# A change to a kernel

A Trainium2 kernel in raw Bass. Each change is traced through the code before it is run; then its result is given, and at the end why.

## The inputs

From the reference program:

~~~python
D_MODEL = 1024
BATCH = 1
SEQ = 512
DEPTH = 2
GRID_W = 64
CTX_LEN = 256
N_MIXERS = 2
N_ATTN_LAYERS = (DEPTH + N_MIXERS - 1) // N_MIXERS
N_RET_LAYERS = DEPTH // N_MIXERS
HEAD_DIM = 64
N_HEADS = D_MODEL // HEAD_DIM
N_KV_HEADS = N_HEADS // 4
GQA_GROUP = N_HEADS // N_KV_HEADS
WINDOW = 128
ATTN_BLOCK = 128
ATTN_PROJ = (N_HEADS + 2 * N_KV_HEADS) * HEAD_DIM
RET_HEADS = D_MODEL // 256
RET_QK_DIM = D_MODEL // RET_HEADS
RET_V_DIM = 2 * D_MODEL // RET_HEADS
RET_VWIDTH = 2 * D_MODEL
RET_CHUNK = 128
RET_PROJ = 2 * D_MODEL + 2 * RET_VWIDTH
D_FF = -(-8 * D_MODEL // (3 * 256)) * 256
ROPE_BASE = 10000.0
EPS = 1e-6
NEG_INF = -1e30
N_GROUPS = 4
GROUP_W = D_MODEL // N_GROUPS
HEADS = 4
HEAD_DIM_2 = GROUP_W // HEADS
CHUNK = 128
DIFF_QK = HEAD_DIM_2 // 2
ROT_HALF = DIFF_QK // 2
ROPE_THETA = 10000.0
Q_BLOCK = 128
D_FF_2 = 2816
G_AU, G_AV, G_BX, G_BB, G_BC, G_CF, G_DQ, G_DK, G_DV = range(9)
IN_COLS = 9 * GROUP_W
KV_COL0 = G_DK * GROUP_W
def setup_inputs(seed=0):
    out = dict(first_inputs(seed))
    for name, value in second_inputs(seed + 1).items():
        if name != "x":
            out[name + "_2"] = value
    return out
def setup_inputs(seed=0):
    import zlib
    import numpy as np
    out = dict(_drawn_inputs(seed))
    spreads = {}
    factors = {'norm1_g': 6.986,
     'norm2_g': 5.839,
     'attn_q_norm': 8.0,
     'attn_k_norm': 8.0,
     'attn_sink': 8.0,
     'ret_gn_g': 8.0,
     'norm1_g_2': 5.331,
     'norm2_g_2': 26.606,
     'gmlp_bs_2': 64.0,
     'lambda_q1_2': 41.89,
     'lambda_k1_2': 5.937,
     'lambda_q2_2': 119.643,
     'lambda_k2_2': 8.0,
     'subln_g_2': 200.0,
     'final_g_2': 23.787,
     'gmlp_ws_2': 2.704}
    for name, (base, spread) in spreads.items():
        noise = np.random.default_rng([zlib.crc32(name.encode()), seed]).standard_normal(out[name].shape)
        drawn = base * np.exp(spread * noise) if base else spread * noise
        out[name] = jnp.asarray(drawn.astype(out[name].dtype))
    for name, factor in factors.items():
        out[name] = (out[name] * factor).astype(out[name].dtype)
    return out
~~~

## The kernel

This version passes the check below. Parts that the changes do not touch are left out, as marked.

~~~python
from contextlib import ExitStack
import concourse.bass as bass
from concourse import mybir
import numpy as np
ALU = mybir.AluOpType
ACT = mybir.ActivationFunctionType
F32 = mybir.dt.float32
F32R = mybir.dt.float32r
BF16 = mybir.dt.bfloat16
AX = mybir.AxisListType.X
P = 128
D = 1024
KT = D // P
S = 512
L = 256
T = S + L
FF = 2816
FT = FF // P
CH = 2
FC = FT // CH
NV = 6 * D // P
NA = 6 * D // 512
A0 = 4
# ... lines 24 to 26 left out
ALL = ((0, S, 0), (S, T, 1))
IMG = ((0, S, 0),)
# ... lines 29 to 34 left out
        self.nc, self.ctx, self.values, self.final = nc, ctx, values, final
# ... lines 36 to 41 left out
    def up(self, name, event, by=1):
        h = self.handle(name)
        self.n[name] += by
        self.values[name, event] = self.n[name]
        return h, by
# ... lines 47 to 50 left out
    units, first = [], {}
    def add(key, tensor, indices, n):
        first[key] = len(units)
        units.extend((tensor, i, n) for i in indices)
    def ffn(l):
        for ch in range(CH):
# ... lines 57 to 68 left out
class Memory:
    def __init__(self, nc, ctx):
        self.nc, self.top = nc, (nc.sbuf_base + 63) // 64 * 64
        t = self.tile
        self.X = t("X", [P, KT, T])
        self.HH = t("HH", [P, KT, T], F32R)
        self.HI6 = self.top - 8 * T
        self.HL = t("HL", [P, KT, T], F32R)
# ... lines 77 to 80 left out
        self.WH = [t(f"WH{s}", [P, DUNIT], F32R) for s in range(2)]
        self.WL = [t(f"WL{s}", [P, DUNIT], F32R) for s in range(2)]
        self.MOD = t("MOD", [P, 4, NV, 2])
        self.SCL = t("SCL", [P, 4, 2, KT, 2])
# ... lines 85 to 89 left out
        self.ONE = t("ONE", [P, P])
# ... lines 91 to 93 left out
        self.FG = t("FG", [P, KT])
        self.PS = [ctx.enter_context(nc.psum_tensor(f"PS{b}", [P, 1024], F32)) for b in range(4)]
# ... lines 96 to 99 left out
        self.top = stage
        self.attention()
        self.top = stage
        self.feed_forward()
        self.top = stage
        self.retention()
        self.top = stage
# ... lines 107 to 116 left out
        for i, at in enumerate(FIRST_ADA):
            self.top = at
            self.AR0.append(self.tile(f"AR0{i}", [P, 4, 512]))
        self.top = FIRST_ADA[1] + 4 * 2048
        self.EV0 = self.tile("EV0", [P, 512])
    def feed_forward(self):
        t = self.tile
        self.WK = [t(f"WK{i}", [P, T]) for i in range(3)]
        top = self.top
        self.DH = t("DH", [P, FC, T], F32R)
        self.DL = t("DL", [P, FC, T], F32R)
        self.AT = [t(f"AT{i}", [P, D]) for i in range(3)]
        self.CB = t("CB", [P, 2, D])
        self.top = top
# ... lines 131 to 136 stand in the diff
        self.aK = t("aK", [P, 4, 2, T], F32R)
        self.aV = t("aV", [P, 8, L])
        QS0 = t("aQS0", [P, 16, P], F32R)
        top = self.top
# ... lines 141 to 150 left out
        self.top = top
# ... lines 152 to 161 left out
        top = self.top
# ... lines 163 to 180 left out
        self.top = top
        self.rO = t("rO", [P, 4, S])
        self.rSQ = t("rSQ", [P, 4, S])
        self.top = top + 16 * S + 16 * T
        self.rYH = t("rYH", [P, 4, S], F32R)
        self.rYL = t("rYL", [P, 4, S], F32R)
        self.top = top + 16 * S + 16 * T + 24 * S
        self.rDS = t("rDS", [P, NU])[:, :]
        self.rTMP = t("rTMP", [P, NU])[:, :]
    def mixers(self):
        t = self.tile
        Z = self.top
# ... lines 193 to 213 left out
        top = self.top
# ... lines 215 to 218 left out
        self.top = top
# ... lines 220 to 223 left out
        for i, at in enumerate((Z + 8 * T, Z + 24 * T, self.HI6)):
            self.top = at
            self.CN.append(t(f"CN{i + 1}", [P, 2, S]))
def bank(ps, m):
    return ps[m // 2][:, 512 * (m % 2):512 * (m % 2) + 512]
def flat(t, a, b):
# ... lines 230 to 235 stand in the diff
    return bank(ps, V_PLACES[m // 2])[:, L * (m % 2):L * (m % 2) + L]
# ... lines 237 to 255 left out
    for at, k in enumerate(tiles):
# ... lines 257 to 264 left out
    at, v = {}, 0
    for ch in range(CH):
# ... lines 267 to 274 left out
def tensor_program(PE, M, on, FIRST):
    PS, HH, HL, WH, WL = M.PS, M.HH, M.HL, M.WH, M.WL
    def product(u, dst, src, nk, segs, after=None, ready=None, between=None):
        PE.wait_ge(*on("w_lo", u))
        if after:
            PE.wait_ge(*on(*after))
        hi, lo = src
        for k in range(nk):
            if between:
                between(k)
            if ready:
                PE.wait_ge(*on(ready[0], (*ready[1:], k)))
            for i, (w, h) in enumerate(((WH, hi), (WH, lo), (WL, hi))):
                for a, b, _ in segs:
                    mm = PE.matmul(dst[:, a:b], w[u % 2][:, k * P:(k + 1) * P], h[:, k, a:b],
                                   start=(k == 0 and i == 0), stop=(k == nk - 1 and i == 2))
        mm.then_inc(*on.up("product", u))
    def product_tiles(u, dst, tiles, segs):
        for k in tiles:
            for i, (w, h) in enumerate(((WH, HH), (WH, HL), (WL, HH))):
                for a, b, _ in segs:
                    mm = PE.matmul(dst[:, a:b], w[u % 2][:, k * P:(k + 1) * P], h[:, k, a:b],
# ... lines 297 to 302 stand in the diff
        for k in range(KT):
            if between:
                between(k)
            PE.wait_ge(*on(ready[0], (*ready[1:], k)))
            for v in range(2):
                for i, (w, h) in enumerate(((WH, HH), (WH, HL), (WL, HH))):
                    for a, b, _ in segs:
                        mm = PE.matmul(dst[v][:, a:b], w[(u + v) % 2][:, k * P:(k + 1) * P], h[:, k, a:b],
# ... lines 311 to 317 stand in the diff
                between(at)
            k, m = (at // len(tiles), tiles[at % len(tiles)]) if ready else (at % nk, tiles[at // nk])
            if ready and m == tiles[0]:
                PE.wait_ge(*on(ready[0], (*ready[1:], k0 + k)))
            for i, (h, w) in enumerate(((HH, WH), (HH, WL), (HL, WH))):
                mm = PE.matmul(dst(m), h[:, k0 + k, m * P:(m + 1) * P], w[u % 2][:, k * width:(k + 1) * width],
                               start=(first and k == 0 and i == 0 and not (paired and m % 2)),
# ... lines 325 to 331 stand in the diff
            if half == 0 and before is not None:
# ... lines 333 to 336 left out
            mm.then_inc(*on.up("ada_sum", (l, nb, half)))
    def ada_turn(l, nb, ev):
# ... lines 339 to 341 left out
                           start=True, stop=True)
# ... lines 343 to 362 stand in the diff
        for ch in range(CH):
            up, down = FIRST["up", l, ch], FIRST["down", l, ch]
            for j in range(FC):
# ... lines 366 to 368 left out
                elif ch:
                    free = ("x_down", (l, 0, KT - 2)), ("x_down", (l, 0, KT - 1))
# ... lines 371 to 384 stand in the diff
        def square_sum(p):
# ... lines 386 to 390 left out
        def beside(p, at, squares_at, turn_at):
            if at == squares_at and p != 1:
# ... lines 393 to 399 stand in the diff
                    lambda k: beside(last, k, 3 if p == 3 else 2, 5))
# ... lines 401 to 403 left out
        for half in range(2):
# ... lines 405 to 408 left out
        for step in range(HEADS + LAG + 2):
# ... lines 410 to 451 left out
    def retention():
        for h in range(4):
# ... lines 454 to 460 stand in the diff
                product(u + 1, PS[3], (HH, HL), KT, ALL)
            product(u + 2, bank(PS, 0), (HH, HL), KT, IMG, out(2))
# ... lines 463 to 491 left out
            def variance():
                if h == 0:
                    PE.wait_ge(*on("step", "rON"))
# ... lines 495 to 501 stand in the diff
                if n < 2:
                    PE.wait_ge(*on("r_gated", (h, n)))
                for at in range(8):
# ... lines 505 to 507 left out
                    for i, (wt, y) in enumerate(((WH, M.rYH), (WH, M.rYL), (WL, M.rYH))):
                        col = (v * 4 + k) * P
# ... lines 510 to 525 stand in the diff
                for t in (1, 0):
# ... lines 527 to 580 left out
        for step in range(len(heads) + 3):
# ... lines 582 to 629 left out
    for nb in range(A0):
# ... lines 631 to 651 stand in the diff
    def refill(u):
        if u >= len(UNITS):
            return
        n = UNITS[u][2]
        AC.wait_ge(*on(f"load{u % 2}", u))
        if u > 1:
            AC.wait_ge(*on("product", u - 2))
        AC.activation(M.WH[u % 2][:, 0:n], M.WR[u % 2][:, 0:n], COPY).then_inc(*on.up("w_hi", u))
# ... lines 660 to 664 left out
    def rsqrt(tag, dst, var, tmp, ready):
        AC.wait_ge(*on(*ready))
        AC.activation(dst, var, ACT.Abs_reciprocal_sqrt, bias=M.EPSC[:, 0:1]).then_inc(*on.up("rsqrt", tag))
        AC.wait_ge(*on("rsqrt", tag))
        AC.activation(tmp, dst, SQUARE, scale=0.5 ** 0.5).then_inc(*on.up("rsqrt_half", tag))
    def square(tag, k, n):
        AC.activation(M.WK[k % 2][:, 0:n], X[:, k, 0:n], SQUARE).then_inc(*on.up("squared", (tag, k)))
    def squares(tag, n, tiles):
        for k in tiles:
# ... lines 674 to 704 stand in the diff
                AC.wait_ge(*on("square_summed", (tag, m - 2)))
            square(tag, m, n)
    def feed_forward(l, ada, tag):
# ... lines 708 to 713 left out
        for ch in range(CH):
            up, down = FIRST["up", l, ch], FIRST["down", l, ch]
            for j in range(FC):
# ... lines 717 to 723 left out
                else:
                    AC.activation(SG[:, 0:n], PS[0][:, 0:n], COPY, scale=M.CW[:, l - 2, jj, 1:2]).then_inc(*on.up("conv_mid", (l, jj)))
                    AC.wait_ge(*on("gate_taken_conv", (l, jj)))
                    AC.activation(SG[:, 0:n], SG[:, 0:n], ACT.Silu).then_inc(*on.up("gate_silu", (l, jj)))
# ... lines 728 to 736 stand in the diff
                    if m > 1:
                        AC.wait_ge(*on("square_summed", (tag, m - 2)))
                    square(tag, m, ns)
    def attention():
        u = FIRST["qkv"]
        def key_high(half):
            src = M.aQ[:, 6 + half, :]
# ... lines 744 to 787 left out
        for step in range(HEADS + LAG + 4):
# ... lines 789 to 812 left out
    def retention():
        for h in range(4):
            u = FIRST["ret"] + 16 * h
            def high(what, a, dst):
                AC.wait_ge(*on("r_half", (h, what, a)))
                AC.activation(dst[:, a, 0:S], M.rST[a][:, :], COPY).then_inc(*on.up("r_hi", (h, what, a)))
# ... lines 819 to 856 left out
            for e in range(4):
                AC.wait_ge(*on("r_values", (h, e)))
                AC.activation(M.rSQ[:, e, :], bank(PS, RS_BANKS[e]), SQUARE).then_inc(*on.up("r_squared", (h, e)))
# ... lines 860 to 862 left out
            AC.activation(M.rG[:, 3, :], bank(PS, 2), ACT.Silu).then_inc(*on.up("r_gate", (h, 3)))
# ... lines 864 to 870 stand in the diff
                    for k in (2 * n, 2 * n + 1):
                        if k > 1:
                            AC.wait_ge(*on("square_summed", ("1b", k - 2)))
                        square("1b", k, S)
    def mixers(l):
        segs = segments(l)
        n, nt = segs[-1][1], segs[-1][1] // P
# ... lines 878 to 912 left out
        def high(t, zt):
            AC.wait_ge(*on("product", u + 17))
            AC.wait_ge(*(on("sconv", (l, t - 2)) if t > 1 else on("mix_gated", (l, 0))))
            AC.activation(HH[:, t, 0:n], Z[:, zt, 0:n], COPY).then_inc(*on.up("mix_hi", (l, t)))
# ... lines 917 to 937 left out
        for step in range(len(heads) + 3):
# ... lines 939 to 978 left out
    AC.activation(M.LT[0], M.LT[1], EXP, scale=-1.0).then_inc(*on.up("decay_exp", 0))
# ... lines 980 to 982 left out
# ... lines 983 to 1012 stand in the diff
        if u >= len(UNITS):
            return
        n = UNITS[u][2]
        VE.wait_ge(*on("w_hi", u))
        VE.tensor_tensor(M.WL[u % 2][:, 0:n], M.WR[u % 2][:, 0:n], M.WH[u % 2][:, 0:n].bitcast(F32),
                         ALU.subtract).then_inc(*on.up("w_lo", u))
# ... lines 1019 to 1021 left out
    def ada_finish(l, part, v0, v1):
        VE.wait_ge(*on("ada_turned", (l, v1 // 4 - 1)))
        tr = M.tr.rearrange("p (v j) -> p v j", j=2)
        for j in range(2):
            i = VE.tensor_tensor(MOD[:, l, v0:v1, j], tr[:, v0:v1, j], M.ADB[:, l, v0:v1], ALU.add)
        step(i, ("mod", l, part))
        scales(l, part, v0, v1)
    def scales(l, part, v0, v1):
        for which in range(2):
# ... lines 1031 to 1051 left out
    def newton(tag, dst, var, tmp):
        VE.wait_ge(*on("rsqrt_half", tag))
# ... lines 1054 to 1097 stand in the diff
                                            ALU.mult, ALU.add)
            i.then_inc(*on.up("x_out", (l, n)))
            refill(u + n + 2)
    def feed_forward(l, ada):
        segs = segments(l)
        n = segs[-1][1]
        SG, HF = M.WK[0], M.WK[1]
        slots = ada_slots()
# ... lines 1106 to 1112 stand in the diff
                if l > 1:
# ... lines 1114 to 1122 left out
                    ada_tiles(ada, slots["up", ch, j][:1])
# ... lines 1124 to 1126 left out
                if jj:
                    VE.wait_ge(*on("d_lo", (l, ch, j - 1) if j else (l, ch - 1, FC - 1)))
                VE.tensor_tensor(HF[:, 0:n], SG[:, 0:n], PS[1][:, 0:n], ALU.mult).then_inc(*on.up("up_taken", (l, jj)))
                VE.wait_ge(*on("d_hi", (l, jj)))
                VE.tensor_tensor(M.DL[:, j, 0:n], HF[:, 0:n], M.DH[:, j, 0:n].bitcast(F32),
# ... lines 1132 to 1144 stand in the diff
                    ada_bias(ada)
    def attention():
        u = FIRST["qkv"]
        VE.wait_ge(*on("table", "attention"))
        def key_low(half):
            src = M.aQ[:, 6 + half, :]
# ... lines 1151 to 1194 left out
        for at in range(HEADS + LAG + 5):
# ... lines 1196 to 1223 left out
    def retention():
# ... lines 1225 to 1239 left out
        for h in range(4):
# ... lines 1241 to 1277 left out
            def low(m):
                VE.wait_ge(*on("rA_hi", (h, m)))
                VE.tensor_tensor(M.rAL[:, m, :], M.rST[m % 2][:, :], M.rAH[:, m, :].bitcast(F32),
                                 ALU.subtract).then_inc(*on.up("rA_lo", (h, m)))
# ... lines 1282 to 1315 left out
            for e in range(5):
# ... lines 1317 to 1322 left out
                if e > 0:
# ... lines 1324 to 1330 stand in the diff
                    f = 2 * n + v
                    i = VE.scalar_tensor_tensor(X[:, f, 0:S], PS[half][:, 512 * v:512 * v + 512], MOD[:, 1, 16 + f, 0:1],
                                                X[:, f, 0:S], ALU.mult, ALU.add)
                i.then_inc(*on.up("r_out", (h, n)))
                refill(u + 14 + n)
    def mixers(l):
        segs = segments(l)
        n, nt = segs[-1][1], segs[-1][1] // P
# ... lines 1339 to 1360 left out
            VE.tensor_scalar(LAM[:, 2:3], LAM[:, 2:3], lam0, -1.0, ALU.add, ALU.mult).then_inc(*on.up("step", ("lambda", l, 2)))
            VE.tensor_scalar(M.SLG[:, :], M.SLG[:, :], 1.0 - lam0, None, ALU.mult).then_inc(*on.up("step", ("subln", l)))
# ... lines 1363 to 1414 left out
        def low(k, a, b, src, event):
            VE.wait_ge(*on("mix_hi", event))
            VE.tensor_tensor(HL[:, k, a:b], src, HH[:, k, a:b].bitcast(F32), ALU.subtract).then_inc(*on.up("mix_lo", event))
# ... lines 1418 to 1431 left out
        for at in range(6 * pace + 7):
# ... lines 1433 to 1484 left out
    VE.memset(M.ONE[:, :], 1.0 / D)
    VE.memset(M.EPSC[:, :], EPS)
# ... lines 1487 to 1525 stand in the diff
            if v > 2:
                PO.wait_ge(*on("ada_taken", (l, v - 3)))
            PO.dma_start(M.AT[v % 3][:, :], dram["adat"][l - 1, v]).then_inc(*on.up(f"mod_load{v % 3}", (l, v), 16))
    def attention():
        PO.wait_ge(*on("aSK", 0))
# ... lines 1531 to 1548 left out
        segs = segments(l)
# ... lines 1550 to 1555 left out
def sync_program(SP, M, on, FIRST, UNITS, dram, out):
# ... lines 1557 to 1563 left out
    def ada(l, nb, half, buf, after=None):
# ... lines 1565 to 1569 left out
        for t, src in loads:
            SP.dma_start(t, src).then_inc(*on.up("table", name, 16))
    def feed_forward(l):
        for ch in range(CH):
# ... lines 1574 to 1585 left out
    for half in range(2):
# ... lines 1587 to 1589 left out
        for half in range(2):
# ... lines 1591 to 1606 left out
    for t, src in ((M.aSK[:, :], dram["sink"]), (M.aMK[:, 0:P], dram["mask"][:, 3 * P:4 * P]),
                   (M.aMK[:, 4 * P:5 * P], dram["mask"][:, 5 * P:6 * P])):
# ... lines 1609 to 1615 left out
    SP.wait_ge(*on("product", FIRST["down", 0, 1] + KT - 1))
    SP.wait_ge(*on("ada_taken", (1, NV - 1)))
    table("retention", ((M.rCOS[:, :], dram["cos256"]), (M.rSIN[:, :], dram["sin256"]), (M.rGG[:, :], dram["gngain"])))
    u = FIRST["ret"]
    for h in range(4):
# ... lines 1621 to 1632 stand in the diff
        SP.wait_ge(*on("ada_taken", (l, NV - 1)))
# ... lines 1634 to 1646 left out
        if l == 2:
            SP.dma_start(M.CC[:, :, :, :], dram["dft256"].rearrange("p q (m k) -> p q m k", m=2)).then_inc(*on.up("dft_ctx", l, 16))
        u = FIRST["out", l]
        for n in range(KT):
            load(u + n + 2)
# ... lines 1652 to 1661 stand in the diff
    n = np.arange(S)
# ... lines 1663 to 1765 left out
    for final in (False, True):
# ... lines 1767 to 1769 left out
        units, first = plan_units()
# ... lines 1771 to 1788 left out
~~~

## The check

Each version is built for the chip and then run in the instruction-level simulator with its race detector on. The run must end, and the outputs must be finite and agree with the reference within bounds. A version can fail by a data race, a semaphore race, a deadlock, NaN or inf, wrong values, a read of memory that it has not written, or a refusal by the build. The simulator fills memory that was never written with NaN and refuses most reads of bytes that still belong to an earlier tile.

## Change 1, to the kernel above

~~~diff
--- before.py
+++ after.py
@@ -131,6 +131,10 @@
         self.TT = [t(f"TT{i}", [P, T]) for i in range(5)]
         self.RS = t("RS", [P, T])
         self.RI = t("RI", [P, T])
+        self.top = top + 2 * 4 * FC * T
+        self.RI2 = t("RI2", [P, T])
+        self.RS2 = t("RS2", [P, T])
+        self.TT2 = [t(f"TT2{i}", [P, S]) for i in range(5)]
     def attention(self):
         t = self.tile
         self.aQ = t("aQ", [P, 8, T])
@@ -230,6 +234,18 @@
     return t[:, a:b, :].rearrange("p a b -> p (a b)")
 def segments(l):
     return ALL if l in (0, 2) else IMG
+def groups(tag):
+    if tag in ("1b", "3b", "final"):
+        return (0, L, 0), (L, S, 0)
+    return ALL if tag != "2a" else ALL[::-1]
+def tail_tiles(tag):
+    return {"1b": ((4, 5), (6, 7)), "2a": ((), (7,)), "0a": ((), ())}.get(tag, ((6,), (7,)))
+def piece(tag, k, g):
+    return (tag, k, g) if k in sum(tail_tiles(tag), ()) else (tag, k)
+def norm_tiles(M, tag):
+    return (M.RI2, M.RS2, M.TT2) if tag in ("1a", "2a", "3a", "final") else (M.RI, M.RS, M.TT)
+def mean_place(ps, tag):
+    return ps[0] if tag in ("1a", "2a", "3a") else ps[2]
 QK = (8, 9, 0, 1, 2, 3, 4, 5, 6, 7)
 V_PLACES = (0, 1, 2)
 def v_place(ps, m):
@@ -297,6 +313,48 @@
                                    start=(k == 0 and i == 0), stop=(k == KT - 1 and i == 2))
         if k == KT - 1:
             mm.then_inc(*on.up("product", u))
+    def product_groups(u, dst, tag, between):
+        for g, (a, b, _) in enumerate(groups(tag)):
+            for k0, k1 in ((0, KT // 2), (KT // 2, KT)) if g == 0 else ((0, KT),):
+                for v in range(2):
+                    if g == 0 and k0 == 0:
+                        PE.wait_ge(*on("w_lo", u + v))
+                    for k in range(k0, k1):
+                        between(g, v, k)
+                        if v == 0:
+                            PE.wait_ge(*on("h_lo", (tag, g, k)))
+                        for i, (w, h) in enumerate(((WH, HH), (WH, HL), (WL, HH))):
+                            mm = PE.matmul(dst[v][:, a:b], w[(u + v) % 2][:, k * P:(k + 1) * P], h[:, k, a:b],
+                                           start=(k == 0 and i == 0), stop=(k == KT - 1 and i == 2))
+                    if g == 1:
+                        mm.then_inc(*on.up("product", u + v))
+    def product_tail(u, src, nk, tag, after):
+        hi, lo = src
+        for g, (a, b, _) in enumerate(groups(tag)):
+            for v in range(2):
+                if g == 0:
+                    PE.wait_ge(*on("w_lo", u + v))
+                    PE.wait_ge(*on(*after[v]))
+                for k in range(nk):
+                    beside_tail(tag, g, v, k)
+                    for i, (w, h) in enumerate(((WH, hi), (WH, lo), (WL, hi))):
+                        mm = PE.matmul(PS[v][:, a:b], w[(u + v) % 2][:, k * P:(k + 1) * P], h[:, k, a:b],
+                                       start=(k == 0 and i == 0), stop=(k == nk - 1 and i == 2))
+                mm.then_inc(*(on.up("product", u + v) if g else on.up("tail", (tag, v))))
+    def mean_part(tag, g, i):
+        a, b, _ = groups(tag)[g]
+        PE.wait_ge(*(on("squared", piece(tag, KT - 1, g)) if i else on("square_summed", piece(tag, KT - 2, g))))
+        mm = PE.matmul(mean_place(PS, tag)[:, a:b], M.ONE[:, :], M.WK[(2, 1)[i]][:, a:b], start=(i == 0), stop=(i == 1))
+        if i == 1:
+            mm.then_inc(*on.up("mean_square", (tag, g)))
+    def beside_tail(tag, g, v, k):
+        if g == 1 and v == 0 and k in (2, 5):
+            mean_part(tag, 0, k // 5)
+    def beside_head(tag):
+        def between(g, v, k):
+            if g == 0 and v == 0 and k in (2, 3):
+                mean_part(tag, 1, k - 2)
+        return between
     def product_pair(u, dst, segs, ready, between=None):
         for v in range(2):
             PE.wait_ge(*on("w_lo", u + v))
@@ -311,7 +369,7 @@
                                        start=(k == 0 and i == 0), stop=(k == KT - 1 and i == 2))
                 if k == KT - 1:
                     mm.then_inc(*on.up("product", u + v))
-    def product_rows(u, nk, k0, width, tiles, dst, first, last, ready=None, paired=False, event=None, between=None):
+    def product_rows(u, nk, k0, width, tiles, dst, first, last, ready=None, paired=False, event=None, between=None, done=True):
         PE.wait_ge(*on("w_lo", u))
         for at in range(nk * len(tiles)):
             if between:
@@ -325,7 +383,8 @@
                                stop=(last and k == nk - 1 and i == 2 and not (paired and m % 2 == 0)))
             if event and k == nk - 1 and event(m):
                 mm.then_inc(*on.up(*event(m)))
-        mm.then_inc(*on.up("product", u))
+        if done:
+            mm.then_inc(*on.up("product", u))
     def ada_sum(l, nb, buf, before):
         for half in range(2):
             PE.wait_ge(*on(f"ada_load{2 * (nb % 2) + half}", (l, nb)))
@@ -343,20 +402,21 @@
         mm.then_inc(*on.up("ada_turned", (l, nb)))
     def before_part(l, nb):
         return (l, nb - 1) if nb else (l - 1, NA - 1) if l else None
-    def mean_square(tag, segs):
-        for i, t in enumerate((M.WK[2], M.WK[1])):
-            PE.wait_ge(*(on("squared", (tag, KT - 1)) if i else on("square_summed", (tag, KT - 2))))
-            for a, b, _ in segs:
-                mm = PE.matmul(PS[2][:, a:b], M.ONE[:, :], t[:, a:b], start=(i == 0), stop=(i == 1))
-        mm.then_inc(*on.up("mean_square", tag))
+    def first_mean_square():
+        for i in range(2):
+            PE.wait_ge(*(on("squared", ("0a", KT - 1)) if i else on("square_summed", ("0a", KT - 2))))
+            for a, b, _ in ALL:
+                mm = PE.matmul(PS[2][:, a:b], M.ONE[:, :], M.WK[(2, 1)[i]][:, a:b], start=(i == 0), stop=(i == 1))
+        mm.then_inc(*on.up("mean_square", "0a"))
     def project(l, segs, between=None):
         u = FIRST["out", l]
         if l == 0:
             PE.wait_ge(*on("o_lo", (5, 1)))
         if l:
             product_pair(u, PS, segs, ("mix_lo", l), between)
-        for n in range(2 * (l > 0), KT):
+        for n in range(2 * (l > 0), KT - 2):
             product(u + n, PS[n % 2], (HH, HL), KT, segs, ("x_out", (l, n - 2)) if n > 1 else None)
+        product_tail(u + KT - 2, (HH, HL), KT, f"{l}b", [("x_out", (l, n)) for n in (KT - 4, KT - 3)])
     def feed_forward(l):
         segs = segments(l)
         gate = "gate_taken" if l < 2 else "gate_taken_conv"
@@ -371,14 +431,22 @@
                 else:
                     free = None, None
                 if jj == 0:
-                    product_pair(up, PS, segs, ("h_lo", f"{l}b"))
+                    product_groups(up, PS, f"{l}b", beside_head(f"{l}b"))
                     continue
                 product(up + 2 * j, PS[0], (HH, HL), KT, segs, free[0])
                 product(up + 2 * j + 1, PS[1], (HH, HL), KT, segs, free[1])
-            for m in range(KT):
+            for m in range(KT if ch == 0 or l == 1 else KT - 2):
                 after = (None, ("up_taken", (l, (ch + 1) * FC - 1)), (gate, (l, (ch + 1) * FC - 1)))[m] if m < 3 else \
                     ("x_down", (l, ch, m - 2))
-                product(down + m, PS[m % 2 if m else 2], (M.DH, M.DL), FC, segs, after, ("d_lo", l, ch) if m == 0 else None)
+                product(down + m, PS[m % 2 if m else 2], (M.DH, M.DL), FC, segs, after, ("d_lo", l, ch) if m == 0 else None,
+                        context_mean if ch and m == KT - 1 else None)
+        if l != 1:
+            product_tail(down + KT - 2, (M.DH, M.DL), FC, {0: "1a", 2: "3a", 3: "final"}[l],
+                         [("x_down", (l, 1, m)) for m in (KT - 4, KT - 3)])
+    def context_mean(k):
+        if k == 7:
+            for i in range(2):
+                mean_part("2a", 0, i)
     def attention():
         u = FIRST["qkv"]
         buf = (flat(M.aV, 0, 8).rearrange("p (a n) -> p a n", a=4), M.aAR)
@@ -393,7 +461,7 @@
                 square_sum(p)
             if at == turn_at and p > 1:
                 ada_turn(0, A0 + QK[p], M.aKF)
-        product_pair(u, PS, ALL, ("h_lo", "0a"))
+        product_pair(u, PS, ALL, ("h_lo", "0a", 0))
         for p in range(2, 10):
             last = p - 1 if p > 2 else 0
             product(u + p, PS[p % 2], (HH, HL), KT, ALL, ("q_squared", QK[p - 2]) if p > 3 else None, None,
@@ -454,7 +522,7 @@
             u = FIRST["ret"] + 16 * h
             out = lambda n: ("r_out", (h - 1, n)) if h else None
             if h == 0:
-                product_pair(u, PS[2:4], ALL, ("h_lo", "1a"))
+                product_groups(u, PS[2:4], "1a", beside_head("1a"))
             else:
                 PE.wait_ge(*on("r_gated", (h - 1, 3)))
                 product(u, PS[2], (HH, HL), KT, ALL)
@@ -495,7 +563,7 @@
                 PE.wait_ge(*on("r_square_sum", h))
                 PE.matmul(bank(PS, 6), M.rON[:, :], M.rSQ[:, 0, :], start=True, stop=True).then_inc(*on.up("r_var", h))
             product(u + 11, bank(PS, 2), (HH, HL), KT, IMG, ("rV_raw", (h, 5)), None, lambda k: variance() if k == 5 else None)
-            for n in range(4):
+            for n in range(4 if h < 3 else 2):
                 half, w = n % 2, u + 12 + n
                 PE.wait_ge(*on("w_lo", w))
                 PE.wait_ge(*(on("r_out", (h, n - 2)) if n > 1 else on("r_gate", (h, 2 + n))))
@@ -510,16 +578,36 @@
                         mm = PE.matmul(PS[half][:, 512 * v:512 * v + 512], wt[w % 2][:, col:col + P], y[:, k, :],
                                        start=(k == 0 and i == 0), stop=(k == 3 and i == 2))
                 mm.then_inc(*on.up("product", w))
+        for g, (a, b, _) in enumerate(groups("1b")):
+            for half in range(2):
+                w = u + 14 + half
+                if g == 0:
+                    PE.wait_ge(*on("w_lo", w))
+                    PE.wait_ge(*on("r_out", (3, half)))
+                for at in range(8):
+                    beside_tail("1b", g, half, at)
+                    c, k = 512 * (at // 4), at % 4
+                    for i, (wt, y) in enumerate(((WH, M.rYH), (WH, M.rYL), (WL, M.rYH))):
+                        mm = PE.matmul(PS[half][:, c + a:c + b], wt[w % 2][:, at * P:(at + 1) * P], y[:, k, a:b],
+                                       start=(k == 0 and i == 0), stop=(k == 3 and i == 2))
+                mm.then_inc(*(on.up("product", w) if g else on.up("tail", ("1b", half))))
     def mixers(l):
         segs = segments(l)
         n, nt = segs[-1][1], segs[-1][1] // P
         u = FIRST["zin", l]
         place = lambda m: row_place(PS, m)
-        for v in range(2):
-            product_rows(u + v, 4, 4 * v, L, range(nt), place, v == 0, v == 1, ("h_lo", f"{l}a"), True)
+        def image_mean(at):
+            if at in (4, 6):
+                mean_part(f"{l}a", 1, at // 6)
+        for g, tiles in enumerate((range(4, 6), range(4)) if l == 2 else (range(4),)):
+            for v in range(2):
+                product_rows(u + v, 4, 4 * v, L, tiles, place, v == 0, v == 1, ("h_lo", f"{l}a", g), True, None,
+                             image_mean if g == 0 and v == 0 else None, l == 3 or g == 1)
         mixed = [PS[3], PS[2]]
         for p in range(ROWS_AT):
             z = MIX[p]
+            if z == 12 and l == 3:
+                PE.wait_ge(*on("h_lo", ("3a", 1, KT - 1)))
             if p == MIXED_AT:
                 PE.wait_ge(*on("av_normed", l))
                 PE.wait_ge(*on("table", f"mixers{l}"))
@@ -631,21 +719,17 @@
         ada_sum(0, nb, M.AR0[2 * (nb % 2):2 * (nb % 2) + 2], before_part(0, nb))
         ada_turn(0, nb, M.EV0)
         if nb == A0 - 2:
-            mean_square("0a", ALL)
+            first_mean_square()
     attention()
     project(0, ALL)
-    mean_square("0b", ALL)
     feed_forward(0)
-    mean_square("1a", ALL)
     retention()
-    mean_square("1b", IMG)
     feed_forward(1)
-    mean_square("2a", ALL)
     for l in (2, 3):
         project(l, segments(l), mixers(l))
-        mean_square(f"{l}b", segments(l))
         feed_forward(l)
-        mean_square("3a" if l == 2 else "final", segments(l))
+    for i in range(2):
+        mean_part("final", 1, i)
 def scalar_program(AC, M, on, FIRST, UNITS):
     PS, X, HH, MOD = M.PS, M.X, M.HH, M.MOD
     COPY, SQUARE, IDENT, EXP = ACT.Copy, ACT.Square, ACT.Identity, ACT.Exp
@@ -674,31 +758,69 @@
             if k > 1:
                 AC.wait_ge(*on("square_summed", (tag, k - 2)))
             square(tag, k, n)
-    def root(tag, n):
-        rsqrt(tag, M.RI[:, 0:n], PS[2][:, 0:n], M.RS[:, 0:n], ("mean_square", tag))
-    def norm(tag, l, which, segs):
-        n = segs[-1][1]
-        if tag == "0a":
-            AC.wait_ge(*on("step", ("scl", 0, 1)))
-        else:
-            root(tag, n)
+    def first_norm():
+        AC.wait_ge(*on("step", ("scl", 0, 1)))
         for k in range(KT):
             t = M.TT[k % 5]
-            AC.wait_ge(*on("h_scaled", (tag, k)))
-            if k == 0 and tag != "0a":
-                for a, b, j in segs:
-                    i = AC.activation(HH[:, k, a:b], t[:, a:b], IDENT, bias=MOD[:, l, 24 * which + k, j:j + 1])
-            else:
-                for a, b, j in segs:
-                    i = AC.activation(t[:, a:b], t[:, a:b], IDENT, bias=MOD[:, l, 24 * which + k, j:j + 1],
-                                      scale=M.SCL[:, l, which, k, j:j + 1])
-                i.then_inc(*on.up("h_whole", (tag, k)))
-                AC.wait_ge(*on("h_whole", (tag, k)))
-                i = AC.activation(HH[:, k, 0:n], t[:, 0:n], COPY)
-            i.then_inc(*on.up("h_hi", (tag, k)))
+            AC.wait_ge(*on("h_scaled", ("0a", 0, k)))
+            for a, b, j in ALL:
+                i = AC.activation(t[:, a:b], t[:, a:b], IDENT, bias=MOD[:, 0, k, j:j + 1], scale=M.SCL[:, 0, 0, k, j:j + 1])
+            i.then_inc(*on.up("h_whole", k))
+            AC.wait_ge(*on("h_whole", k))
+            AC.activation(HH[:, k, :], t[:, :], COPY).then_inc(*on.up("h_hi", ("0a", 0, k)))
+    def tail_square(tag, k, g):
+        a, b, _ = groups(tag)[g]
+        AC.wait_ge(*on("square_summed", piece(tag, k - 2, g)))
+        AC.activation(M.WK[k % 2][:, a:b], X[:, k, a:b], SQUARE).then_inc(*on.up("squared", (tag, k, g)))
+    def root(tag, g):
+        a, b, _ = groups(tag)[g]
+        RI, RS, _ = norm_tiles(M, tag)
+        rsqrt((tag, g), RI[:, a:b], mean_place(PS, tag)[:, a:b], RS[:, a:b], ("mean_square", (tag, g)))
+    def high(tag, l, which, g, tiles):
+        a, b, j = groups(tag)[g]
+        for k in tiles:
+            AC.wait_ge(*on("h_scaled", (tag, g, k)))
+            AC.activation(HH[:, k, a:b], norm_tiles(M, tag)[2][(KT * g + k) % 5][:, 0:b - a], IDENT,
+                          bias=MOD[:, l, 24 * which + k, j:j + 1]).then_inc(*on.up("h_hi", (tag, g, k)))
+    def norm(tag, l, which, made, c):
+        first, second = tail_tiles(tag)
+        for v, tiles in enumerate((first, second)):
+            for k in tiles:
+                AC.wait_ge(*on(*made(v, 0)))
+                tail_square(tag, k, 0)
+        root(tag, 0)
+        refill(c)
+        high(tag, l, which, 0, range(1))
+        for k in first:
+            AC.wait_ge(*on(*made(0, 1)))
+            tail_square(tag, k, 1)
+        high(tag, l, which, 0, range(1, 2))
+        refill(c + 1)
+        for k in second:
+            AC.wait_ge(*on(*made(1, 1)))
+            tail_square(tag, k, 1)
+        high(tag, l, which, 0, range(2, 5))
+        root(tag, 1)
+        high(tag, l, which, 0, range(5, KT))
+        high(tag, l, which, 1, range(KT))
+    def norm_context_first(c):
+        tail_square("2a", KT - 1, 0)
+        root("2a", 0)
+        high("2a", 2, 0, 0, range(KT))
+        refill(c + 1)
+        AC.wait_ge(*on("x_down", (1, 1, KT - 1)))
+        tail_square("2a", KT - 1, 1)
+        root("2a", 1)
+        high("2a", 2, 0, 1, range(KT))
+    def last_norm():
+        for g in range(2):
+            for v in range(2):
+                AC.wait_ge(*on("x_down", (3, 1, KT - 2 + v, g)))
+                tail_square("final", KT - 2 + v, g)
+            root("final", g)
     def project(l, tag, n):
         u = FIRST["out", l]
-        for m in range(KT):
+        for m in range(KT - 2):
             refill(u + m + 2)
             AC.wait_ge(*on("x_out", (l, m)))
             if m > 1:
@@ -728,9 +850,9 @@
                 refill(u + 3)
                 AC.wait_ge(*on("up_taken", (l, jj)))
                 AC.activation(M.DH[:, j, 0:n], HF[:, 0:n], COPY).then_inc(*on.up("d_hi", (l, jj)))
-            for m in range(KT):
+            for m in range(KT if ch == 0 else KT - 1 if tag == "2a" else KT - 2):
                 refill(down + m + 2)
-                if ch == CH - 1 and tag:
+                if ch == CH - 1:
                     AC.wait_ge(*on("x_down", (l, ch, m)))
                     if tag == "2a" and m == 0:
                         AC.wait_ge(*on("x_load", 1))
@@ -864,7 +986,7 @@
             for e in range(4):
                 AC.wait_ge(*on("y", (h, e)))
                 AC.activation(M.rYH[:, e, :], M.rO[:, e, :], COPY).then_inc(*on.up("y_hi", (h, e)))
-            for n in range(4):
+            for n in range(4 if h < 3 else 2):
                 refill(u + 14 + n)
                 if h == 3:
                     AC.wait_ge(*on("r_out", (3, n)))
@@ -983,30 +1105,30 @@
     ada_copy(0, 1, M.EV0[:, :])
     squares("0a", T, range(4, KT))
     ada_copy(0, 2, M.EV0[:, :])
-    root("0a", T)
+    rsqrt("0a", M.RI[:, 0:T], PS[2][:, 0:T], M.RS[:, 0:T], ("mean_square", "0a"))
     ada_copy(0, 3, M.EV0[:, :])
     refill(0)
     refill(1)
-    norm("0a", 0, 0, ALL)
+    first_norm()
     attention()
     project(0, "0b", T)
-    norm("0b", 0, 1, ALL)
+    norm("0b", 0, 1, lambda v, g: ("x_out", (0, KT - 2 + v, g)), FIRST["up", 0, 0])
     feed_forward(0, 1, "1a")
-    norm("1a", 1, 0, ALL)
+    norm("1a", 1, 0, lambda v, g: ("x_down", (0, 1, KT - 2 + v, g)), FIRST["ret"])
     retention()
-    norm("1b", 1, 1, IMG)
+    norm("1b", 1, 1, lambda v, g: ("r_out", (3, 2 + v, g)), FIRST["up", 1, 0])
     feed_forward(1, 2, "2a")
-    norm("2a", 2, 0, ALL)
+    norm_context_first(FIRST["zin", 2])
     for l in (2, 3):
         n = segments(l)[-1][1]
         mixers(l)
         AC.wait_ge(*on("mix_lo", (l, 7)))
         project(l, f"{l}b", n)
-        norm(f"{l}b", l, 1, segments(l))
+        norm(f"{l}b", l, 1, lambda v, g: ("x_out", (l, KT - 2 + v, g)), FIRST["up", l, 0])
         feed_forward(l, 3 if l == 2 else None, "3a" if l == 2 else "final")
         if l == 2:
-            norm("3a", 3, 0, ALL)
-    rsqrt("final", M.RI[:, 0:S], PS[2][:, 0:S], M.RS[:, 0:S], ("mean_square", "final"))
+            norm("3a", 3, 0, lambda v, g: ("x_down", (2, 1, KT - 2 + v, g)), FIRST["zin", 3])
+    last_norm()
 def vector_program(VE, M, on, FIRST, UNITS):
     PS, X, HH, HL, MOD, SCL = M.PS, M.X, M.HH, M.HL, M.MOD, M.SCL
     def refill(u):
@@ -1054,44 +1176,124 @@
         step(VE.scalar_tensor_tensor(tmp, var, EPS, tmp, ALU.add, ALU.mult), ("newton", tag))
         VE.scalar_tensor_tensor(dst, tmp, 1.5, dst, ALU.subtract, ALU.mult, reverse0=True).then_inc(*on.up("rms", tag))
         VE.wait_ge(*on("rms", tag))
-    def norm(tag, l, which, segs, modulation=None):
-        n = segs[-1][1]
-        first = 0
-        newton(tag, M.RI[:, 0:n], PS[2][:, 0:n], M.RS[:, 0:n])
-        def low(k):
-            t = M.TT[k % 5]
-            VE.wait_ge(*on("h_hi", (tag, k)))
-            if k == 0 and modulation is None:
-                for a, b, j in segs:
-                    i = VE.scalar_tensor_tensor(HL[:, k, a:b], t[:, a:b], MOD[:, l, 24 * which + k, j:j + 1],
-                                                HH[:, k, a:b].bitcast(F32), ALU.add, ALU.subtract)
-            else:
-                i = VE.tensor_tensor(HL[:, k, 0:n], t[:, 0:n], HH[:, k, 0:n].bitcast(F32), ALU.subtract)
-            i.then_inc(*on.up("h_lo", (tag, k)))
+    def first_norm():
+        newton("0a", M.RI[:, 0:T], PS[2][:, 0:T], M.RS[:, 0:T])
         def scaled(k):
-            t = M.TT[k % 5]
             if k > 4:
-                VE.wait_ge(*on("h_lo", (tag, k - 5)))
-            if k == 0 and modulation is None:
-                for a, b, j in segs:
-                    i = VE.scalar_tensor_tensor(t[:, a:b], X[:, k, a:b], SCL[:, l, which, k, j:j + 1],
-                                                M.RI[:, a:b], ALU.mult, ALU.mult)
-            else:
-                i = VE.tensor_tensor(t[:, 0:n], X[:, k, 0:n], M.RI[:, 0:n], ALU.mult)
-            i.then_inc(*on.up("h_scaled", (tag, k)))
-        if modulation is not None:
-            first = 5
-            for k in range(first):
-                scaled(k)
-            modulation()
+                VE.wait_ge(*on("h_lo", ("0a", 0, k - 5)))
+            VE.tensor_tensor(M.TT[k % 5][:, :], X[:, k, :], M.RI[:, :], ALU.mult).then_inc(*on.up("h_scaled", ("0a", 0, k)))
+        for k in range(5):
+            scaled(k)
+        ada_finish(0, 1, 0, 4 * A0)
+        refill(0)
+        refill(1)
         for k in range(KT + 2):
-            if first <= k < KT:
+            if 5 <= k < KT:
                 scaled(k)
             if k > 1:
-                low(k - 2)
+                VE.wait_ge(*on("h_hi", ("0a", 0, k - 2)))
+                VE.tensor_tensor(HL[:, k - 2, :], M.TT[(k - 2) % 5][:, :], HH[:, k - 2, :].bitcast(F32),
+                                 ALU.subtract).then_inc(*on.up("h_lo", ("0a", 0, k - 2)))
+    def root(tag, g):
+        a, b, _ = groups(tag)[g]
+        RI, RS, _ = norm_tiles(M, tag)
+        newton((tag, g), RI[:, a:b], mean_place(PS, tag)[:, a:b], RS[:, a:b])
+    def scaled(tag, l, which, g, k):
+        a, b, j = groups(tag)[g]
+        RI, _, TT = norm_tiles(M, tag)
+        at = KT * g + k
+        if at > 4:
+            VE.wait_ge(*on("h_lo", (tag, (at - 5) // KT, (at - 5) % KT)))
+        VE.scalar_tensor_tensor(TT[at % 5][:, 0:b - a], X[:, k, a:b], SCL[:, l, which, k, j:j + 1], RI[:, a:b],
+                                ALU.mult, ALU.mult).then_inc(*on.up("h_scaled", (tag, g, k)))
+    def low(tag, l, which, g, k):
+        a, b, j = groups(tag)[g]
+        VE.wait_ge(*on("h_hi", (tag, g, k)))
+        VE.scalar_tensor_tensor(HL[:, k, a:b], norm_tiles(M, tag)[2][(KT * g + k) % 5][:, 0:b - a],
+                                MOD[:, l, 24 * which + k, j:j + 1], HH[:, k, a:b].bitcast(F32),
+                                ALU.add, ALU.subtract).then_inc(*on.up("h_lo", (tag, g, k)))
+    def norm(tag, l, which, update, c):
+        at = (tag, l, which)
+        update(0, 0)
+        update(1, 0)
+        root(tag, 0)
+        scaled(*at, 0, 0)
+        update(0, 1)
+        scaled(*at, 0, 1)
+        low(*at, 0, 0)
+        refill(c)
+        scaled(*at, 0, 2)
+        low(*at, 0, 1)
+        update(1, 1)
+        scaled(*at, 0, 3)
+        low(*at, 0, 2)
+        refill(c + 1)
+        for k in range(4, 7):
+            scaled(*at, 0, k)
+            low(*at, 0, k - 1)
+        root(tag, 1)
+        scaled(*at, 0, 7)
+        low(*at, 0, 6)
+        scaled(*at, 1, 0)
+        low(*at, 0, 7)
+        for k in range(1, KT):
+            scaled(*at, 1, k)
+            low(*at, 1, k - 1)
+        low(*at, 1, 7)
+    def norm_context_first(c):
+        for g in range(2):
+            if g == 1:
+                down(1, 1, KT - 1, IMG, PS[1])
+                refill(c + 1)
+            root("2a", g)
+            for k in range(KT + 1):
+                if k < KT:
+                    scaled("2a", 2, 0, g, k)
+                if k:
+                    low("2a", 2, 0, g, k - 1)
+    def last_norm():
+        def scale(g, tiles):
+            a, b, _ = groups("final")[g]
+            for k in tiles:
+                VE.scalar_tensor_tensor(X[:, k, a:b], X[:, k, a:b], M.FG[:, k:k + 1], M.RI2[:, a:b], ALU.mult,
+                                        ALU.mult).then_inc(*on.up("final", (k, g)))
+        update = down_tail(3, "final")
+        update(0, 0)
+        update(1, 0)
+        root("final", 0)
+        scale(0, range(4))
+        update(0, 1)
+        scale(0, range(4, KT))
+        update(1, 1)
+        root("final", 1)
+        scale(1, range(KT))
+    def down(l, ch, m, segs, src, *group):
+        down = FIRST["down", l, ch]
+        VE.wait_ge(*(on("tail", (group[0], m - KT + 2)) if group and group[1] == 0 else on("product", down + m)))
+        for a, b, j in segs:
+            i = VE.scalar_tensor_tensor(X[:, m, a:b], src[:, a:b], MOD[:, l, 40 + m, j:j + 1], X[:, m, a:b], ALU.mult, ALU.add)
+        i.then_inc(*on.up("x_down", (l, ch, m, *group[1:])))
+    def down_tail(l, tag):
+        return lambda v, g: down(l, 1, KT - 2 + v, groups(tag)[g:g + 1], PS[v], tag, g)
+    def out_tail(l):
+        def update(v, g):
+            a, b, j = groups(f"{l}b")[g]
+            n = KT - 2 + v
+            VE.wait_ge(*(on("product", FIRST["out", l] + n) if g else on("tail", (f"{l}b", v))))
+            VE.scalar_tensor_tensor(X[:, n, a:b], PS[v][:, a:b], MOD[:, l, 16 + n, j:j + 1], X[:, n, a:b],
+                                    ALU.mult, ALU.add).then_inc(*on.up("x_out", (l, n, g)))
+        return update
+    def retention_tail(v, g):
+        a, b, _ = groups("1b")[g]
+        VE.wait_ge(*(on("product", FIRST["ret"] + 62 + v) if g else on("tail", ("1b", v))))
+        for e in range(2):
+            f = 4 + 2 * v + e
+            i = VE.scalar_tensor_tensor(X[:, f, a:b], PS[v][:, 512 * e + a:512 * e + b], MOD[:, 1, 16 + f, 0:1],
+                                        X[:, f, a:b], ALU.mult, ALU.add)
+        i.then_inc(*on.up("r_out", (3, 2 + v, g)))
     def project(l, segs):
         u = FIRST["out", l]
-        for n in range(KT):
+        for n in range(KT - 2):
             VE.wait_ge(*on("product", u + n))
             for a, b, j in segs:
                 i = VE.scalar_tensor_tensor(X[:, n, a:b], PS[n % 2][:, a:b], MOD[:, l, 16 + n, j:j + 1], X[:, n, a:b],
@@ -1106,7 +1308,7 @@
         if ada is not None:
             VE.wait_ge(*on("cb", ada))
         for ch in range(CH):
-            up, down = FIRST["up", l, ch], FIRST["down", l, ch]
+            up, first = FIRST["up", l, ch], FIRST["down", l, ch]
             for j in range(FC):
                 jj, u = ch * FC + j, up + 2 * j
                 refill(u + 2)
@@ -1132,13 +1334,9 @@
                                  ALU.subtract).then_inc(*on.up("d_lo", (l, ch, j)))
                 if ada is not None:
                     ada_tiles(ada, slots["up", ch, j][1:])
-            for m in range(KT):
-                VE.wait_ge(*on("product", down + m))
-                for a, b, j in segs:
-                    i = VE.scalar_tensor_tensor(X[:, m, a:b], PS[m % 2 if m else 2][:, a:b], MOD[:, l, 40 + m, j:j + 1],
-                                                X[:, m, a:b], ALU.mult, ALU.add)
-                i.then_inc(*on.up("x_down", (l, ch, m)))
-                refill(down + m + 2)
+            for m in range(KT if ch == 0 else KT - 1 if l == 1 else KT - 2):
+                down(l, ch, m, segs, PS[m % 2 if m else 2])
+                refill(first + m + 2)
                 if ada is not None:
                     ada_tiles(ada, slots.get(("down", ch, m), ()))
                 if ada is not None and ch == CH - 1 and m == 0:
@@ -1324,7 +1522,7 @@
                     VE.wait_ge(*on("y_hi", (h, e - 1)))
                     VE.tensor_tensor(M.rYL[:, e - 1, :], M.rO[:, e - 1, :], M.rYH[:, e - 1, :].bitcast(F32),
                                      ALU.subtract).then_inc(*on.up("y_lo", (h, e - 1)))
-            for n in range(4):
+            for n in range(4 if h < 3 else 2):
                 half = n % 2
                 VE.wait_ge(*on("product", u + 12 + n))
                 for v in range(2):
@@ -1487,39 +1685,37 @@
     VE.memset(M.CAC[:, :, :, :], 0.0).then_inc(*on.up("c_zero", 0))
     VE.wait_ge(*on("small", 0))
     log_sigmoid()
-    def first_modulation():
-        ada_finish(0, 1, 0, 4 * A0)
-        refill(0)
-        refill(1)
-    norm("0a", 0, 0, ALL, first_modulation)
+    first_norm()
     attention()
     project(0, ALL)
-    norm("0b", 0, 1, ALL)
+    norm("0b", 0, 1, out_tail(0), FIRST["up", 0, 0])
     feed_forward(0, 1)
-    norm("1a", 1, 0, ALL)
+    norm("1a", 1, 0, down_tail(0, "1a"), FIRST["ret"])
     retention()
-    norm("1b", 1, 1, IMG)
+    norm("1b", 1, 1, retention_tail, FIRST["up", 1, 0])
     feed_forward(1, 2)
-    norm("2a", 2, 0, ALL)
+    norm_context_first(FIRST["zin", 2])
     for l in (2, 3):
         mixers(l)
         project(l, segments(l))
-        norm(f"{l}b", l, 1, segments(l))
+        norm(f"{l}b", l, 1, out_tail(l), FIRST["up", l, 0])
         feed_forward(l, 3 if l == 2 else None)
         if l == 2:
-            norm("3a", 3, 0, ALL)
-    newton("final", M.RI[:, 0:S], PS[2][:, 0:S], M.RS[:, 0:S])
-    for k in range(KT):
-        VE.scalar_tensor_tensor(X[:, k, 0:S], X[:, k, 0:S], M.FG[:, k:k + 1], M.RI[:, :][:, 0:S], ALU.mult,
-                                ALU.mult).then_inc(*on.up("final", k))
+            norm("3a", 3, 0, down_tail(2, "3a"), FIRST["zin", 3])
+    last_norm()
 def pool_program(PO, M, on, dram):
     X, WK = M.X, M.WK
     def squares(tag, n):
         PO.memset(WK[2][:, 0:n], 0.0).then_inc(*on.up("square_summed", (tag, -1)))
-        for k in range(KT - 1):
-            PO.wait_ge(*on("squared", (tag, k)))
-            PO.wait_ge(*on("square_summed", (tag, k - 1)))
-            PO.tensor_tensor(WK[2][:, 0:n], WK[2][:, 0:n], WK[k % 2][:, 0:n], ALU.add).then_inc(*on.up("square_summed", (tag, k)))
+        tail = [k for k in sum(tail_tiles(tag), ()) if k < KT - 1]
+        pieces = [((tag, k), 0, n, k) for k in range(KT - 1 - len(tail))]
+        pieces += [((tag, k, g), a, b, k) for g, (a, b, _) in enumerate(groups(tag)) for k in tail]
+        done = (tag, -1)
+        for event, a, b, k in pieces:
+            PO.wait_ge(*on("squared", event))
+            PO.wait_ge(*on("square_summed", done))
+            PO.tensor_tensor(WK[2][:, a:b], WK[2][:, a:b], WK[k % 2][:, a:b], ALU.add).then_inc(*on.up("square_summed", event))
+            done = event
     def modulation(l):
         PO.dma_start(flat(M.CB, 0, 2), dram["cb"][min(l // 2, 1)]).then_inc(*on.up("cb_load", l, 16))
         for v in range(NV):
@@ -1621,12 +1817,12 @@
         if h:
             SP.wait_ge(*on("r_out", (h - 1, 3)))
         if h == 1:
-            SP.wait_ge(*on("h_lo", ("1a", KT - 1)))
+            SP.wait_ge(*on("h_lo", ("1a", 1, KT - 1)))
             SP.dma_start(M.X[:, :, S:T], dram["xc2"].rearrange("p (k t) -> p k t", k=KT)).then_inc(*on.up("x_load", 1, 16))
         SP.dma_start(M.rDS, dram["dist"]).then_inc(*on.up("r_dist_load", h, 16))
         for n in range(16):
             load(u + 16 * h + n + 2)
-    SP.wait_ge(*on("r_out", (3, 3)))
+    SP.wait_ge(*on("r_out", (3, 3, 1)))
     feed_forward(1)
     for l in (2, 3):
         SP.wait_ge(*on("product", FIRST["down", l - 1, 1] + KT - 1))
@@ -1652,10 +1848,11 @@
         if l == 2:
             SP.wait_ge(*on("mix_lo", (l, 7)))
         feed_forward(l)
-    for k in range(KT):
-        SP.wait_ge(*on("final", k))
-        SP.dma_start(out[k], M.X[:, k, 0:S]).then_inc(*on.up("stored", k, 16))
-    SP.wait_ge(*on("stored", KT - 1))
+    for g, (a, b, _) in enumerate(groups("final")):
+        for k in range(KT):
+            SP.wait_ge(*on("final", (k, g)))
+            SP.dma_start(out[k][:, a:b], M.X[:, k, a:b]).then_inc(*on.up("stored", 0, 16))
+    SP.wait_ge(*on("stored", 0))
 def rotary(dim, feature):
     f = np.float32
     half = dim // 4
~~~

### Trace

1. The hunks, in the diff's order.
   - Memory: RI2, RS2, TT2 placed at `top + 2 * 4 * FC * T`.
   - Helpers: `groups`, `tail_tiles`, `piece`, `norm_tiles`, `mean_place`.
   - Tensor: `product_groups`, `product_tail`, `mean_part`, the `beside_*` hooks, `done=`, `context_mean`, the split last two tiles of out/down/retention, and split zin rows. Banks of PS[0], PS[1], PS[2], PS[3]; semaphores product, tail, mean_square.
   - Scalar and Vector: norms per column group, tail squares, refills moved inside norms.
   - Pool: square sums in pieces on WK[2].
   - Sync: renamed waits, output stored in halves on one "stored" count.

2. Space. DH and DL take 4·11·768 = 33,792 B each, so the new base is AT's start. AT is 3·4096 and CB is 8192, together 20,480 B. RI2 3072 + RS2 3072 + TT2 5·2048 = 16,384 B fits inside that. TT2 is S wide and the largest group is 512, so `0:b - a` stays inside. No growth.

3. Does RI2/TT2 collide with AT/CB in use? Vector runs the ada tiles, and `ada_bias` at down m == 0, before `update(0, 0)`. Scalar writes RI2 only after `mean_square`, which follows squares of x_down tile 6. Those uses of AT and CB come first. Retention's and the mixers' tables load after the last down product and `ada_taken`; these waits do not name the norm's end. Whether such a table shares RI2's or TT2's bytes depends on omitted layout lines, so this is not settled.

4. The 1b norm uses the old TT/RI while retention's tail still reads rYH. TT, RS and RI cover stage+9216 to stage+30720. rYH starts at its own `top` + 8192 + 12288 = `top` + 20480. It clears RI once `top` is at least stage+10240; the allocations before it are left out. Open as well.

5. HH/HL overwritten under the tail? For 0b, g0 is columns 0:512 and g1 is 512:768. `high(..., 0, ...)` follows root 0, which follows `mean_part(tag, 0, 1)` inside g1. PE starts and completes matmuls in program order, so all g0 reads are over. Group 1 writes follow `mean_part(tag, 1, 1)`, issued in the head after the whole tail. Closed.

6. Tail squares by hand, tag 0b. Pool pieces are tiles 0..5 whole, (6, g0), (6, g1). Scalar squares tile 6 g0 after `square_summed` (0b,4) into WK[0], then tile 7 g0 after (0b,5) into WK[1]. `mean_part` g0 reads WK[2] after (0b,6,0), then WK[1] after squared (0b,7,0). For 1b: tiles 0..3 whole, then 4,5,6 for g0, then 4,5,6 for g1. Tile 6 waits for `piece` (1b,4,g), tile 7 for (1b,5,g). Scalar's order 4,5 / 6,7 matches Pool's. For 2a, tile 6 is whole and only tile 7 is split. Names agree.

7. Deadlock through refills? Vector's project ends at n = 5 with refill(u+7). `refill(c)` is u+8; Scalar needs product u+6, emitted at g1 v0. PE at g1 v0 k=5 waits on squared tile 7 g0, which Scalar issues before root 0 and `refill(c)`. `refill(c + 1)` needs product u+7, at the end of g1. The head's v = 0 first half needs w_lo(c) and h_lo g0 0..3. v = 1 needs w_lo(c+1), and Vector reaches that before h_lo 3. The head's k=2,3 mean of group 1 needs x_out(7, 1), which is before `scaled(*at, 0, 3)`, and the squares, which Scalar makes before high 2. No cycle.

8. Context first, 2a. `context_mean` at k=7 of down m=7 needs ("2a",6) and squared ("2a",7,0). Scalar does the latter in `norm_context_first` before waiting on x_down 7. It writes PS[0] bank 1, unused by IMG products. Then zin l=2, tiles 4,5: `at` is 0..7, the mean of group 1 at 4 and 6. It waits on x_down 7, which Vector performs after its eight context tiles without needing zin. `done` is false for g0, so products u and u+1 increment once each, in g1. Closed.

9. For zin l=3, `image_mean` writes PS[0][:, 512:768] during image rows. The full definition of `row_place` is omitted, so whether rows use that bank is not settled.

10. PSUM in the heads. 0b groups lie in different banks. For 1b and 3b both halves share a bank: can the head write 0:256 while `update(0, 1)` reads 256:512? `update(0, 1)` precedes `low(*at, 0, 0)`, whose h_lo PE awaits. `update(1, 1)` precedes h_lo 2, and v = 1 starts after v = 0 waited for h_lo 3. Closed.

11. PSUM in the tails. In 1b, 3b and final, g0 v0 increments tail, then PE runs g0 v1 and begins g1 v0 in the same bank. Vector's `update(0, 0)` reads columns 0:256 of it. The first ordering back to PE is `mean_part` at k=2, so the writes of k = 0, 1 have no wait on that read. The bytes are disjoint, and the set bits cleared by `start` leave g0's finished data alone. The Trainium skill (PSUM page) makes a collision of simultaneous access to one bank × quadrant. The read begins during g0 v1, which for 3b is 8·3 = 24 matmuls of 256 columns, over 2 µs even at the warm rate. Vector's 256-element update takes roughly 0.4 µs by the VectorE page. PE's g0 v1 waits for w_lo(u+7), Vector's last item before `update(0, 0)`. Overlap is improbable, though only timing prevents it. A detector that demands order per bank would report it. `update(1, 0)` against g1 v1 is ordered by the k=5 wait.

12. Means at PS[0] for 1a and 3a: g0's mean overwrites columns 0:512 after the tile 6 update of g0, proved by the square chain, while g1 products use bank 1. Group 1's mean comes after `update(0, 1)`. Retention's u+2 product into bank 0 follows h_lo of group 1, hence both roots. Closed.

13. Arithmetic and names. `scaled` gives X·scale·RI, and Scalar and Vector both add MOD, so HH + HL is the same sum. `first_norm` keeps scale and bias on Scalar. x_down keys `(l, 1, m, g)` match the lambdas. Vector's renamed `first` avoids shadowing `down`. The final stores: 16 DMAs × 16 = 256, and `on("stored", 0)` holds the last value, the full total. The halves are disjoint.

14. Weighed: no certain fault is met. The riskiest new access is PE's g1 write beside Vector's g0 read in one bank (step 11), followed by the unseen overlays of steps 3, 4 and 9. The k=2 and k=5 waits on squares, `mean_part(tag, 0, k // 5)`, order the rest of the tail's group 1 writes after Vector's group 0 reads. The forecast is a pass, with a data race as the main alternative.

Verdict before the run: it passes the check (chance of passing: 62 in 100).

### Result

The version failed with a data race.

~~~text
PsumBankConflict: PSUM bank conflict (core 0): PE WRITE(PS0) and the earlier DVE READ(PS0) both use PSUM bank 0, partitions 0-31, and nothing orders them: the earlier instruction is DVE instruction #1220 and engine PE is only synchronized with DVE instructions through #1219.
Prior Instruction I-25402 : DVE TensorScalarPtr wait:S[tail]>=5 out=[dt.float32@X_49_set+3072:[[6144, 128], [1, 256]]] in=[dt.float32@PS0_set:[[1024, 128], [1, 256]], dt.float32@MOD_59_set+136:[[384, 128], [1, 1]], dt.float32@X_49_set+3072:[[6144, 128], [1, 256]]] op0=AluOpType.mult reverse0=False op1=AluOpType.add reverse1=False apply_transpose=False is_tensor_scalar_addr=False is_scalar_tensor_tensor=True is_tensor_tensor_scan=False negate_second_output=False 
Current Instruction I-8873 :  PE Matmult out=[dt.float32@PS0_set+256:[[1024, 128], [1, 256]]] in=[dt.float32r@rYH_150_set+256:[[2048, 128], [1, 256]], dt.float32r@WH0_55_set:[[1408, 128], [1, 128]]] start_tensor_calc=True stop_tensor_calc=False tile_size=(128, 128) tile_position=(0, 0) 
~~~

## Trying a fix

Step 11 found this: DVE instruction #1220 is `retention_tail(0, 0)`, reading PS0 columns 0:256; PE's group 1 matmul writes from PS0+256 with DVE known only through #1219. Group 1 must await each half's group 0 update, likewise in `product_tail` for 3b and final.

~~~diff
--- before.py
+++ after.py
@@ -336,4 +336,7 @@
                     PE.wait_ge(*on("w_lo", u + v))
                     PE.wait_ge(*on(*after[v]))
+                elif a < S:
+                    what, key = after[v]
+                    PE.wait_ge(*on(what, (*key[:-1], key[-1] + 2, 0)))
                 for k in range(nk):
                     beside_tail(tag, g, v, k)
@@ -585,4 +588,6 @@
                     PE.wait_ge(*on("w_lo", w))
                     PE.wait_ge(*on("r_out", (3, half)))
+                else:
+                    PE.wait_ge(*on("r_out", (3, 2 + half, 0)))
                 for at in range(8):
                     beside_tail("1b", g, half, at)
~~~

The new waits name the last event of the group 0 update, `(3, 2 + half, 0)` for r_out and tiles 6 and 7 for x_out and x_down, so that bank is read before PE writes it again. Vector needs only the group 0 tail increments for these updates, already issued, so no cycle forms. No counts or space change. The left-out overlays of steps 3, 4 and 9, and the later mixers, remain the main risk. Chance of passing: 75 in 100.

The patched version failed with a data race.

~~~text
RaceCondition: Single-core race (core 0)
WRITE(RI_120) without proper synchronization with prior op READ(rYH_150) which is PE instruction #7852, but this WRITE is only synchronized with PE instructions through #7845.
Prior Instruction I-8899 :  PE Matmult out=[dt.float32@PS0_set+768:[[1024, 128], [1, 256]]] in=[dt.float32r@rYH_150_set+1792:[[2048, 128], [1, 256]], dt.float32r@WH0_55_set+896:[[1408, 128], [1, 128]]] start_tensor_calc=False stop_tensor_calc=False tile_size=(128, 128) tile_position=(0, 0) 
Current Instruction I-21047 : ACT Activation wait:S[mean_square]>=6 out=[dt.float32@RI_120_set:[[768, 128], [1, 256]]] in=[dt.float32@PS2_set:[[1024, 128], [1, 256]], dt.float32@EPSC_67_set:[[1, 128], [1, 1]], 1, 0] func=ActivationFunctionType.Abs_reciprocal_sqrt  update:S[rsqrt]++1
~~~

### A second try, on top of the first

The bank conflict is gone, and a fault that it hid shows: the overlay left open in step 4. Scalar's `root("1b", 0)` writes RI[:, 0:256] after mean_square, the k=5 hook, whose last matmul is #7845. PE #7852 is the group 1, half 0 matmul at `at` 7, reading rYH+1792, which is k=3, columns 256:512. RI lies at stage+27648, so rYH must start between stage+19456 and stage+21504. RS, TT3 and TT4 then share bytes with rYH, and RI with rYL too. The change started this norm before the tail's reads end. A repair needs scratch clear of both tiles. RI2's place also holds AT and CB, which Pool likely refills early. DL, from stage+43008, lies past rYL's end, at most stage+37888, and is written only after the norm.

~~~diff
--- before.py
+++ after.py
@@ -136,4 +136,8 @@
         self.RS2 = t("RS2", [P, T])
         self.TT2 = [t(f"TT2{i}", [P, S]) for i in range(5)]
+        self.top = top + 4 * FC * T
+        self.RIR = t("RIR", [P, S])
+        self.RSR = t("RSR", [P, S])
+        self.TTR = [t(f"TTR{i}", [P, S]) for i in range(5)]
     def attention(self):
         t = self.tile
@@ -244,4 +248,6 @@
     return (tag, k, g) if k in sum(tail_tiles(tag), ()) else (tag, k)
 def norm_tiles(M, tag):
+    if tag == "1b":
+        return M.RIR, M.RSR, M.TTR
     return (M.RI2, M.RS2, M.TT2) if tag in ("1a", "2a", "3a", "final") else (M.RI, M.RS, M.TT)
 def mean_place(ps, tag):
~~~

The new tiles take 2048·7 = 14,336 bytes of DL's 33,792, so no space is added. Nothing in the retention tail reads there, and earlier retention accesses precede the group 0 mean. DL's first write in the next feed-forward follows the head product and thus every h_lo. Scalar and Vector pick the tiles through `norm_tiles`, so both agree. The mixers' table loads and `row_place`, steps 3 and 9, have not been reached and may still hide a race. Chance of passing: 66 in 100.

The patched version passed the check.

The first try's run tested the added waits alone: the bank conflict of the first message did not return. The new scratch ran only together with those waits, and the patched version was not run on a chip. This is a cure by added waits and separate scratch, and the column groups stay. It gives up PE's start on half 0 of group 1 before Vector's group 0 update of that half. The wait added for half 1 brings no new order, because half 1's read was already ordered by the k=5 wait. The second try says that a repair "needs" scratch clear of both tiles. Starting the norm's writes only after the tail's last read would have been another repair. Pool refilling AT and CB early was a guess at left-out lines. That every earlier retention access to DL's bytes is over by the group 0 mean also rests partly on left-out lines; the run that passed reported no race there.

## Why change 1 failed

The rule is an order per PSUM bank and quadrant, whatever the columns; it comes from the first message and the Trainium skill's PSUM page. Before the change, each tile's product ended whole, and for the last two tiles of 1b and 3b PE awaited a Vector event after that tile's update, the norm's `h_lo`, before it wrote the same PS tile again.

The second fault's rule is that a tile laid over another may be written only after the last use of the bytes they share, here PE's reads. `mean_square("1b", IMG)` used to follow every retention product, so the norm began after PE's reads.

On a chip, harm from the bank conflict needs simultaneous access. Twenty-four matmuls separate the two by time alone, so harm is possible but unlikely (not run).

The trace in hindsight. Step 11 found the exact pair, the missing wait and the tags 1b, 3b and final, then set it aside: "Overlap is improbable, though only timing prevents it." It even wrote "A detector that demands order per bank would report it." The check runs with such a detector, and a duration estimate adds no order.

Step 4 named the second fault and left it open. The second message settles it: retention's `top` lies within 1024 bytes of stage, far below the stage+10240 that would clear RI.

Step 14 is therefore false where it says "no certain fault is met": step 11 had already shown an access pair with no order in one bank. Its forecast of a pass was wrong.

Step 11 also described PE's last waits with project's `w_lo(u+7)`. For 1b, the first of these tags reached, they are `PE.wait_ge(*on("w_lo", w))` and `PE.wait_ge(*on("r_out", (3, half)))` with `half` 1. Neither follows `retention_tail(0, 0)`, so the missing order stands. The 24 matmuls hold for 1b and 3b; final has 11·3 = 33.

To carry over. When a product is split into column groups so that Vector can read one while PE writes the next, check that the groups lie in different PSUM banks or quadrants, or that a semaphore orders read before write. Time between them does not count as order. When the split also starts the next stage early, check that its scratch shares no bytes with operands that PE still reads, or that its first write there is ordered after the last of those reads.
